# Start-up phase: RMS statistics and scaling of the four token tiles shared between ScalarE and VectorE, filler matmuls on TensorE, and the gate on the first weight loads

A Trainium2 kernel in raw Bass, reviewed for correctness before it was run.

## The reference

~~~python
import math
import jax, jax.numpy as jnp
from jax import lax
import numpy as np
D_MODEL = 1024
BATCH = 1
SEQ = 512
DEPTH = 1
CHUNK = 64
N_LEFT_CHUNKS = 8
BAND = (N_LEFT_CHUNKS + 1) * CHUNK
HEAD_DIM = 64
N_HEADS_A = 8
N_HEADS_B = 8
WIDTH_A = N_HEADS_A * HEAD_DIM
WIDTH_B = N_HEADS_B * HEAD_DIM
POOL_WINDOWS = (2, 4, 8, 16)
N_POOL_GROUPS = len(POOL_WINDOWS)
POOL_GROUP_DIM = D_MODEL // 8
WIDTH_C = N_POOL_GROUPS * POOL_GROUP_DIM
N_BRANCHES = 3
MAX_REL_DIST = 2 * CHUNK
REL_TABLE = MAX_REL_DIST + CHUNK
D_FF = 2816
CONV_WIDTH = 3
Q_BLOCK = 128
EPS = 1e-6
IN_SIZES = (WIDTH_A, WIDTH_A, WIDTH_A, WIDTH_B, WIDTH_B, WIDTH_B, WIDTH_C,
            N_BRANCHES * D_MODEL)
IN_COLS = sum(IN_SIZES)
IN_SPLITS = [int(v) for v in np.cumsum(IN_SIZES)[:-1]]
kernel_name = "hybrid_chunk_causal_gated_branches"
def rms_norm(x, gain):
    xf = x.astype(jnp.float32)
    y = xf * lax.rsqrt(jnp.mean(xf * xf, axis=-1, keepdims=True) + EPS)
    return (y * gain.astype(jnp.float32)).astype(x.dtype)
def chunked_rel_attention(q, k, v, g_q, g_k, rel_bias):
    B, S, H, Dh = q.shape
    nc = S // CHUNK
    q = rms_norm(q, g_q)
    k = rms_norm(k, g_k)
    qc = q.reshape(B, nc, CHUNK, H, Dh)
    pad = ((0, 0), (N_LEFT_CHUNKS, 0), (0, 0), (0, 0), (0, 0))
    kp = jnp.pad(k.reshape(B, nc, CHUNK, H, Dh), pad)
    vp = jnp.pad(v.reshape(B, nc, CHUNK, H, Dh), pad)
    k_band = jnp.concatenate([kp[:, j:j + nc] for j in range(N_LEFT_CHUNKS + 1)], axis=2)
    v_band = jnp.concatenate([vp[:, j:j + nc] for j in range(N_LEFT_CHUNKS + 1)], axis=2)
    logits = jnp.einsum('bcqhd,bckhd->bhcqk', qc, k_band).astype(jnp.float32) / math.sqrt(Dh)
    q_off = jnp.arange(CHUNK)[:, None] + N_LEFT_CHUNKS * CHUNK
    k_off = jnp.arange(BAND)[None, :]
    rel = jnp.clip(q_off - k_off, -(CHUNK - 1), MAX_REL_DIST) + (CHUNK - 1)
    bias = rel_bias.astype(jnp.float32)[:, rel]
    valid = (jnp.arange(nc)[:, None] + k_off // CHUNK - N_LEFT_CHUNKS) >= 0
    logits = jnp.where(valid[None, None, :, None, :], logits + bias[None, :, None], -1e30)
    p = jax.nn.softmax(logits, axis=-1)
    out = jnp.einsum('bhcqk,bckhd->bcqhd', p.astype(v.dtype), v_band)
    return out.reshape(B, S, H * Dh)
def stick_breaking_attention(q, k, v):
    B, S, H, Dh = q.shape
    nb = S // Q_BLOCK
    scale = 1.0 / math.sqrt(Dh)
    qb = q.reshape(B, nb, Q_BLOCK, H, Dh).transpose(1, 0, 2, 3, 4)
    k_pos = jnp.arange(S)
    starts = jnp.arange(nb, dtype=jnp.int32) * Q_BLOCK
    def block(args):
        q_blk, start = args
        z = jnp.einsum('bqhd,bkhd->bhqk', q_blk, k).astype(jnp.float32) * scale
        q_pos = start + jnp.arange(Q_BLOCK)
        before = k_pos[None, :] < q_pos[:, None]
        log_keep = jnp.where(before, jax.nn.log_sigmoid(-z), 0.0)
        tail = lax.cumsum(log_keep, axis=3, reverse=True) - log_keep
        w = jnp.where(before, jnp.exp(jax.nn.log_sigmoid(z) + tail), 0.0)
        return jnp.einsum('bhqk,bkhd->bqhd', w.astype(v.dtype), v)
    out = lax.map(block, (qb, starts))
    return out.transpose(1, 0, 2, 3, 4).reshape(B, S, H * Dh)
def multiscale_pool(u, w_group, scale):
    B, S, _ = u.shape
    uf = u.astype(jnp.float32).reshape(B, S, N_POOL_GROUPS, POOL_GROUP_DIM)
    cs = jnp.pad(jnp.cumsum(uf, axis=1), ((0, 0), (1, 0), (0, 0), (0, 0)))
    t = jnp.arange(S)
    pooled = []
    for g, win in enumerate(POOL_WINDOWS):
        lo = jnp.maximum(t + 1 - win, 0)
        win_sum = cs[:, 1:, g] - cs[:, lo, g]
        count = (t + 1 - lo).astype(jnp.float32)
        pooled.append(win_sum / count[None, :, None])
    pooled = jnp.stack(pooled, axis=2) - uf
    mixed = jnp.einsum('bsgc,gce->bsge', pooled.astype(u.dtype), w_group)
    return mixed.reshape(B, S, WIDTH_C) * scale
def conv_gated_mlp(h, w_up, conv_w, conv_b, w_down):
    S = h.shape[1]
    u = h @ w_up
    up = jnp.pad(u, ((0, 0), (CONV_WIDTH - 1, 0), (0, 0)))
    c = conv_b + conv_w[0] * up[:, 0:S]
    for j in range(1, CONV_WIDTH):
        c = c + conv_w[j] * up[:, j:j + S]
    gate, val = jnp.split(c, 2, axis=-1)
    return (jax.nn.silu(gate) * val) @ w_down
def setup_inputs(seed: int = 0) -> dict:
    key = jax.random.key(seed)
    ks = jax.random.split(key, 20)
    f32 = jnp.float32
    n = lambda k, shape, s: jax.random.normal(k, shape, f32) * s
    L = DEPTH
    return {
        "x": n(ks[0], (BATCH, SEQ, D_MODEL), 1.0),
        "norm_mix": 1.0 + n(ks[1], (L, D_MODEL), 0.05),
        "w_in": n(ks[2], (L, D_MODEL, IN_COLS), D_MODEL ** -0.5),
        "b_gate": n(ks[3], (L, N_BRANCHES * D_MODEL), 0.1),
        "q_norm_a": 1.0 + n(ks[4], (L, HEAD_DIM), 0.05),
        "k_norm_a": 1.0 + n(ks[5], (L, HEAD_DIM), 0.05),
        "rel_bias_a": n(ks[6], (L, N_HEADS_A, REL_TABLE), 0.5),
        "w_pool": n(ks[7], (L, N_POOL_GROUPS, POOL_GROUP_DIM, POOL_GROUP_DIM), POOL_GROUP_DIM ** -0.5),
        "pool_scale": 1.0 + n(ks[8], (L, WIDTH_C), 0.1),
        "w_branch_a": n(ks[9], (L, WIDTH_A, D_MODEL), WIDTH_A ** -0.5),
        "w_branch_b": n(ks[10], (L, WIDTH_B, D_MODEL), WIDTH_B ** -0.5),
        "w_branch_c": n(ks[11], (L, WIDTH_C, D_MODEL), WIDTH_C ** -0.5),
        "w_out": n(ks[12], (L, D_MODEL, D_MODEL), D_MODEL ** -0.5),
        "norm_ffn": 1.0 + n(ks[13], (L, D_MODEL), 0.05),
        "w_up": n(ks[14], (L, D_MODEL, 2 * D_FF), D_MODEL ** -0.5),
        "conv_w": n(ks[15], (L, CONV_WIDTH, 2 * D_FF), CONV_WIDTH ** -0.5),
        "conv_b": n(ks[16], (L, 2 * D_FF), 0.02),
        "w_down": n(ks[17], (L, D_FF, D_MODEL), D_FF ** -0.5),
    }
def reference(x, norm_mix, w_in, b_gate, q_norm_a, k_norm_a, rel_bias_a, w_pool,
              pool_scale, w_branch_a, w_branch_b, w_branch_c, w_out, norm_ffn,
              w_up, conv_w, conv_b, w_down):
    B, S, D = x.shape
    for l in range(DEPTH):
        h = rms_norm(x, norm_mix[l])
        proj = h @ w_in[l]
        q_a, k_a, v_a, q_b, k_b, v_b, u_c, g_logits = jnp.split(proj, IN_SPLITS, axis=-1)
        heads_a = lambda t: t.reshape(B, S, N_HEADS_A, HEAD_DIM)
        heads_b = lambda t: t.reshape(B, S, N_HEADS_B, HEAD_DIM)
        o_a = chunked_rel_attention(heads_a(q_a), heads_a(k_a), heads_a(v_a),
                                    q_norm_a[l], k_norm_a[l], rel_bias_a[l])
        o_b = stick_breaking_attention(heads_b(q_b), heads_b(k_b), heads_b(v_b))
        o_c = multiscale_pool(u_c, w_pool[l], pool_scale[l])
        gates = jax.nn.sigmoid((g_logits + b_gate[l]).astype(jnp.float32)).astype(x.dtype)
        gates = gates.reshape(B, S, N_BRANCHES, D)
        merged = (gates[:, :, 0] * (o_a @ w_branch_a[l])
                  + gates[:, :, 1] * (o_b @ w_branch_b[l])
                  + gates[:, :, 2] * (o_c @ w_branch_c[l]))
        x = x + merged @ w_out[l]
        h2 = rms_norm(x, norm_ffn[l])
        x = x + conv_gated_mlp(h2, w_up[l], conv_w[l], conv_b[l], w_down[l])
    return x
_drawn_inputs = setup_inputs
def setup_inputs(seed=0):
    import zlib
    import numpy as np
    out = dict(_drawn_inputs(seed))
    spreads = {}
    factors = {'q_norm_a': 8.0, 'k_norm_a': 8.0, 'conv_b': 4.229}
    for name, (base, spread) in spreads.items():
        noise = np.random.default_rng([zlib.crc32(name.encode()), seed]).standard_normal(out[name].shape)
        drawn = base * np.exp(spread * noise) if base else spread * noise
        out[name] = __import__('jax').numpy.asarray(drawn.astype(out[name].dtype))
    for name, factor in factors.items():
        out[name] = (out[name] * factor).astype(out[name].dtype)
    return out
~~~

## The kernel before

This version passed the check below.

Parts that the change does not touch are left out, as marked.

~~~python
import concourse.bass as bass
from concourse import mybir
from contextlib import ExitStack
FP32 = mybir.dt.float32
F32R = mybir.dt.float32r
ACT = mybir.ActivationFunctionType
ALU = mybir.AluOpType
P = 128
S = 512
TT = S // P
D = 1024
KD = D // P
HD = 64
PAIRS = 4
WB = 512
KB = WB // P
FF = 2816
KF = FF // P
EPS = 1e-6
REL = 192
REL_ROW = 640
MASKED = -1e30
WINDOWS = (2, 4, 8, 16)
GROUPS = (3, 2, 1, 0)
UNIT = KD * P
Q_A, K_A, V_A, Q_B, K_B, V_B, U_C, GATE = 0, 4, 8, 12, 16, 20, 24, 28
N_QK0 = 0
N_VA = 2
N_VB = 6
N_SLOT = 10
N_MERGE = N_SLOT + 4 * 8 + 2
N_OUT = N_MERGE + 3 * KD
N_UP = N_OUT + KD
N_DOWN = N_UP + 2 * KF
N_END = N_DOWN + KF
S_OFF = (896, 1024, 512, 0)
T_OFF = (0, 512, 1024, 896)
SCORES = 1280
PROJ = (0, 1)
HEAD = (5, 2)
V_A_BANKS = (2, 3, 4, 5)
V_B_BANKS = (6, 7, 0, 1)
PAR_BANK = 6
MIX = 4
def build(nc, x, norm_mix, w_in, b_gate, q_norm_a, k_norm_a, rel_bias_a, w_pool, pool_scale,
          w_branch_a, w_branch_b, w_branch_c, w_out, norm_ffn, w_up, conv_w, conv_b, w_down, out):
    ctx = ExitStack()
    with ctx:
        def sb(name, shape, dt=FP32):
            return ctx.enter_context(nc.sbuf_tensor(name, shape, dt))
        def sem(name):
            return ctx.enter_context(nc.semaphore(name))
        def region(kb, *specs):
            with ExitStack() as scope:
                if kb:
                    scope.enter_context(nc.sbuf_tensor(f"below_{specs[0][0]}", [P, 256 * kb], FP32))
                return [scope.enter_context(nc.sbuf_tensor(n, s, d)) for n, s, d in specs]
# ... lines 58 to 88 left out
        (v_a, v_b, bias_rev, pa1, qk_hi, qk_lo, pt_hi, pt_lo, v_st, pa0, qk_raw, sq, rn, nt, o_sum) = region(
# ... lines 90 to 92 left out
            ("pt_hi", [P, SCORES], F32R), ("pt_lo", [P, SCORES], F32R),
            ("v_st", [P, 2, TT, P], F32R),
            ("pa0", [P, SCORES], FP32),
            ("qk_raw", [P, 2, S], FP32), ("sq", [P, 2, S], FP32), ("rn", [P, 2, S], FP32), ("nt", [P, 2, S], FP32),
            ("o_sum", [P, S], FP32))
        pa = (pa0, pa1)
        keep0, keep1, suffix = region(64 + 59, ("keep0", [P, SCORES], FP32), ("keep1", [P, SCORES], FP32),
                                    ("suffix", [P, SCORES + TT], FP32))
        keep = (keep0, keep1)
        u_pad, = region(64, ("u_pad", [P, 4, 16 + S], FP32))
# ... lines 103 to 112 left out
                                ("act", [P, KF, S], FP32))
        x1, conv_in, conv_out, sg, r_ffn, ffn_t = region(
            76, ("x1", [P, TT, D], FP32), ("conv_in", [P, 4, 2 + S], FP32), ("conv_out", [P, 4, S], FP32),
            ("sg", [P, 2, S], FP32), ("r_ffn", [P, S], FP32), ("ffn_t", [P, 2, S], FP32))
        sq_x1, ss_x1 = region(132, ("sq_x1", [P, 2, S], FP32), ("ss_x1", [P, S], FP32))
        a_hi, a_lo = region(124, ("a_hi", [P, 2, S], F32R), ("a_lo", [P, 2, S], F32R))
        out_sb, = region(92, ("out_sb", [P, 8, S], FP32))
        ps = ctx.enter_context(nc.psum_tensor("ps", [P, 8, S], FP32))
        frow_dram = nc.dram_tensor("rel_bias_rows", (8, REL_ROW), FP32, kind="Internal").ap()
        x_landed = [sem(f"x_landed{t}") for t in range(TT)]
        gmix_landed, gmix_in_psum, gmix_ready = sem("gmix_landed"), sem("gmix_in_psum"), sem("gmix_ready")
        rows_landed, rel_landed, bias_landed, frow_stored = (sem("rows_landed"), sem("rel_landed"),
                                                             sem("bias_landed"), sem("frow_stored"))
        wp_landed = sem("wp_landed")
        xre_landed = [sem("xre_landed0"), sem("xre_landed1")]
        w_landed = [sem("w_landed0"), sem("w_landed1")]
        hi_ready, lo_ready, unit_done = sem("hi_ready"), sem("lo_ready"), sem("unit_done")
        const_step, const_ready, rows_zero = sem("const_step"), sem("const_ready"), sem("rows_zero")
        par_in_psum, par_ready = sem("par_in_psum"), sem("par_ready")
        ssq_done, ln_done, exp0_done, tok_step, rstd_ready = (sem("ssq_done"), sem("ln_done"), sem("exp0_done"),
                                                              sem("tok_step"), sem("rstd_ready"))
        xs_ready, xs_used, h_hi_ready, h_lo_ready = sem("xs_ready"), sem("xs_used"), sem("h_hi_ready"), sem("h_lo_ready")
        frow_step, frow_ready, bias_ready = sem("frow_step"), sem("frow_ready"), sem("bias_ready")
        v_b_half = sem("v_b_half")
        v_stored, v_b_stored = sem("v_stored"), sem("v_b_stored")
        proj_raw, proj_sq = sem("proj_raw"), sem("proj_sq")
        ss_done, ms_done, lnq_done, expq_done, newton_step, rn_ready = (
            sem("ss_done"), sem("ms_done"), sem("lnq_done"), sem("expq_done"), sem("newton_step"), sem("rn_ready"))
        newton_q = sem("newton_q")
        heads_step = sem("heads_step")
        refined, gain_ready = sem("refined"), sem("gain_ready")
        hat_ready, qk_hi_ready, qk_lo_ready = sem("hat_ready"), sem("qk_hi_ready"), sem("qk_lo_ready")
        s_done, negmax_ready, exp_done, recip_done, p_ready = (
            sem("s_done"), sem("negmax_ready"), sem("exp_done"), sem("recip_done"), sem("p_ready"))
        keep_done, beta_done, scan_done = sem("keep_done"), sem("beta_done"), sem("scan_done")
        suffix_init = sem("suffix_init")
        t_done, pt_hi_ready, pt_lo_ready = sem("t_done"), sem("pt_hi_ready"), sem("pt_lo_ready")
        v_hi_ready, v_lo_ready = sem("v_hi_ready"), sem("v_lo_ready")
        pv_done, o_part_ready, o_sum_ready, o_hi_ready, o_lo_ready = (sem("pv_done"), sem("o_part_ready"), sem("o_sum_ready"), sem("o_hi_ready"),
                                                        sem("o_lo_ready"))
        gate_stored = sem("gate_stored")
        u_init, u_stored, win_step, pl_step, pl_ready = (sem("u_init"), sem("u_stored"), sem("win_step"),
                                                         sem("pl_step"), sem("pl_ready"))
# ... lines 156 to 175 left out
        def own(h):
            return slice(HD * h, HD * h + HD)
        def segs():
            return [(qt, S_OFF[qt], P * (qt + 1)) for qt in (3, 2, 1, 0)]
# ... lines 180 to 187 left out
        wu_v = w_up[0].rearrange("(k p) (j c) -> p k j c", p=P, c=P)
        wd_v = w_down[0].rearrange("(k p) (h c) -> p k h c", p=P, h=2)
        out_v = out[0].rearrange("(t p) (h d) -> p t h d", p=P, h=2)
        @block.sync
        def _(sp):
            for t in range(TT):
                sp.dma_start(x_in[:, t, :], xw[:, t, :]).then_inc(x_landed[t], 16)
                if t == 0:
                    sp.dma_start(g_row[:, :], norm_mix[0].rearrange("(k c) -> k c", c=P)).then_inc(gmix_landed, 16)
            def load(n, slot, halves):
                if not (isinstance(n, int) and n < 2):
                    sp.wait_ge(lo_ready, n - 1)
                for i, src in enumerate(halves):
                    k, c = src.shape[1], src.shape[-1]
                    dst = w_raw[:, slot, i * k * c:(i + 1) * k * c].rearrange("p (k c) -> p k c", k=k)
                    sp.dma_start(dst, src).then_inc(w_landed[slot], 16)
            def cols(n, slot, view, j):
                load(n, slot, [view[:, 0:4, j, :], view[:, 4:8, j, :]])
            def values(n0, c0):
                for u in range(4):
                    load(n0 + u, u % 2, [win_c[:, 2 * u + i:2 * u + i + 1, c0:c0 + WB] for i in range(2)])
            cols(N_QK0, 0, win_v, Q_A)
            cols(N_QK0 + 1, 1, win_v, K_A)
            sp.wait_ge(rows_zero, 1)
            for src, (t, c), n in ((conv_w[0, 0], CW0, 44), (conv_w[0, 1], CW1, 44), (b_gate[0], BG, 24),
                                   (norm_ffn[0], GF, 8), (conv_w[0, 2], CW2, 44),
                                   (conv_b[0], CB, 44), (pool_scale[0], PSC, 4)):
                sp.dma_start(rows[c:c + n, t, :], src.rearrange("(r c) -> r c", c=P)).then_inc(rows_landed, 16)
            for src, (t, c) in ((q_norm_a, GQ), (k_norm_a, GK)):
                for i in range(2):
                    sp.dma_start(rows[c:c + 1, t, i * HD:(i + 1) * HD], src[:, :]).then_inc(rows_landed, 16)
            sp.dma_start(frow[:, 1, 0:REL], rel_bias_a[0]).then_inc(rel_landed, 16)
            values(N_VA, V_A * P)
            values(N_VB, V_B * P)
            def slot(s, qj, kj):
                b = N_SLOT + 4 * s
                cols(b, 0, win_v, qj)
                cols(b + 1, 1, win_v, kj)
                cols(b + 2, 0, win_v, GATE + 2 * s)
                cols(b + 3, 1, win_v, GATE + 2 * s + 1)
            slot(0, Q_A + 1, K_A + 1)
            with sp.Fori(1, 3) as s:
                slot(s, s + (Q_A + 1), s + (K_A + 1))
            slot(3, Q_B, K_B)
            with sp.Fori(4, 7) as s:
                slot(s, s + (Q_B - 3), s + (K_B - 3))
            b = N_SLOT + 28
            for i, g in enumerate(GROUPS):
                cols(b + i, i % 2, win_v, U_C + g)
            sp.wait_ge(negmax_ready, 8 * TT)
            sp.dma_start(wp_raw[:, :, :], w_pool[0].rearrange("g c e -> c g e")).then_inc(wp_landed, 16)
            for i in range(2):
                cols(b + 4 + i, i, win_v, GATE + 14 + i)
            sp.wait_ge(p_ready, 16)
            sp.dma_start(x_re[:, :, :], xw[:, 0:2, :]).then_inc(xre_landed[0], 16)
            with sp.Fori(0, KD // 2) as mm:
                for i in range(2):
                    m = mm * 2 + i
                    n = mm * 6 + (N_MERGE + 3 * i)
                    load(n, i, [wa_v[:, :, m, :], wb_v[:, :, m, :]])
                    cols(n + 1, 1 - i, win_v, m + (GATE + 2 * KD))
                    load(n + 2, i, [wc_v[:, 0:2, m, :], wc_v[:, 2:4, m, :]])
            for m in range(4):
                cols(N_OUT + m, m % 2, wo_v, m)
            sp.wait_ge(xre_t_done, 1)
            sp.dma_start(x_re[:, :, :], xw[:, 2:4, :]).then_inc(xre_landed[1], 16)
            with sp.Fori(2, KD // 2) as mm:
                for i in range(2):
# ... lines 256 to 262 left out
            for b8 in range(8):
                sp.wait_ge(out_ready, b8 + 1)
                sp.dma_start(out_v[:, b8 // 2, b8 % 2, :], out_sb[:, b8, :]).then_inc(out_stored, 16)
            sp.wait_ge(out_stored, 8 * 16)
        @block.gpsimd
        def _(pool):
# ... lines 269 to 341 left out
            def x1_sum(m, i):
                pool.wait_ge(x1_sq, m + 1)
                pool.tensor_tensor(ss_x1[:, :], sq_x1[:, (i + 1) % 2, :] if isinstance(m, int) and m == 1
                                   else ss_x1[:, :], sq_x1[:, i, :], ALU.add).then_inc(x1_ss, 1)
            x1_sum(1, 1)
            for m in range(2, 4):
# ... lines 348 to 356 left out
                    pool.wait_ge(sg_ready, j + 1)
                    pool.tensor_tensor(sg[:, i, :], sg[:, i, :], conv_out[:, 2 * i, :], ALU.mult).then_inc(silu_ready, 1)
                    pool.wait_ge(silu_ready, j + 1)
                    pool.wait_ge(conv_done, j * 2 + 2)
                    pool.tensor_tensor(act_sb[:, j, :],
                                       sg[:, i, :], conv_out[:, 2 * i + 1, :], ALU.mult).then_inc(act_ready, 1)
        @block.scalar
        def _(act_e):
            a = act_e
            act = nc.scalar.activation
            def hi(n, slot):
                a.wait_ge(w_landed[slot], ((n // 2 + 1) * 32) if isinstance(n, int) else 0)
                if not (isinstance(n, int) and n < 2):
                    a.wait_ge(unit_done, n - 1)
                act(w_hi[:, slot, :], w_raw[:, slot, :], ACT.Copy).then_inc(hi_ready, 1)
            def hi_at(n, slot, half):
                a.wait_ge(w_landed[slot], half * 32 + 32)
                a.wait_ge(unit_done, n - 1)
                act(w_hi[:, slot, :], w_raw[:, slot, :], ACT.Copy).then_inc(hi_ready, 1)
            a.preload_act_table_set("natural_log_exp_and_others")
            a.wait_ge(const_ready, 1)
            for t in range(TT):
                a.wait_ge(x_landed[t], 16)
                act(squares[:, t, :], x_in[:, t, :], ACT.Square, accum_out=tok[:, 0, t:t + 1]).then_inc(ssq_done, 1)
                a.wait_ge(ssq_done, t + 1)
                act(tok[:, 2, t:t + 1], tok[:, 0, t:t + 1], ACT.Ln, scale=1.0 / D, bias=eps[:, :]).then_inc(ln_done, 1)
                a.wait_ge(ln_done, t + 1)
                act(tok[:, 3, t:t + 1], tok[:, 2, t:t + 1], ACT.Exp, scale=-0.5).then_inc(exp0_done, 1)
            hi(0, 0)
            hi(1, 1)
            a.wait_ge(gmix_ready, 1)
            for k in range(KD):
                a.wait_ge(xs_used, k + 1)
                act(h_hi[:, k, :], ps[:, k, :], ACT.Copy, scale=g_mix[:, k:k + 1]).then_inc(h_hi_ready, 1)
            def after(n):
                hi(n + 2, n % 2)
            def proj_a(t, i, bank, used, prev):
                a.wait_ge(unit_done, used)
                if prev:
                    a.wait_ge(qk_lo_ready, t - 1)
                act(qk_raw[:, i, :], ps[:, bank, :], ACT.Copy).then_inc(proj_raw, 1)
                act(sq[:, i, :], ps[:, bank, :], ACT.Square).then_inc(proj_sq, 1)
            def norms_a(t, bank):
                for i in range(2):
                    a.wait_ge(ss_done, t + (i + 1))
                    act(sq[:, i, :], ps[:, bank + i, :], ACT.Identity, scale=1.0 / HD, bias=eps[:, :])\
                        .then_inc(ms_done, 1)
                for i in range(2):
                    a.wait_ge(ms_done, t + (i + 1))
                    act(rn[:, i, :], sq[:, i, :], ACT.Ln).then_inc(lnq_done, 1)
                for i in range(2):
                    a.wait_ge(lnq_done, t + (i + 1))
                    act(rn[:, i, :], rn[:, i, :], ACT.Exp, scale=-0.5).then_inc(expq_done, 1)
            def hat_hi(t, i):
                a.wait_ge(hat_ready, t + 1)
                act(qk_hi[:, i, :], qk_raw[:, i, :], ACT.Copy).then_inc(qk_hi_ready, 1)
            proj_a(0, 0, 0, N_QK0 + 1, False)
            after(N_QK0)
# ... lines 415 to 422 left out
            after(N_VA + 3)
            act(v_a[:, :, :], ps[:, V_A_BANKS[0]:V_A_BANKS[0] + 4, :], ACT.Copy).then_inc(v_stored, 1)
            for u in range(3):
                after(N_VB + u)
            a.wait_ge(unit_done, N_VB + 4)
            act(v_b[:, 2:4, :], ps[:, V_B_BANKS[2]:V_B_BANKS[2] + 2, :], ACT.Copy).then_inc(v_stored, 1)
            after(N_VB + 3)
            a.wait_ge(par_ready, 1)
            a.wait_ge(v_stored, 2)
            def attn_probs(s, h, branch):
                hh = s * 2 + h
                if branch == "A":
                    for i, (qt, c, n) in enumerate(segs()):
                        a.wait_ge(negmax_ready, hh * 4 + (i + 1))
                        act(pa[h][:, c:c + n], pa[h][:, c:c + n], ACT.Exp, scale=-1.0, bias=hstat[:, h, 0, qt:qt + 1],
                            accum_out=hstat[:, h, 1, qt:qt + 1]).then_inc(exp_done, 1)
                else:
                    a.wait_ge(s_done, s + 1)
                    a.wait_ge(t_done, hh - 1)
                    flat = ps[:, HEAD[h]:HEAD[h] + 3, :].rearrange("p b c -> p (b c)")[:, 0:SCORES]
                    act(keep[h][:, :], flat, ACT.Sigmoid, scale=-0.125).then_inc(keep_done, 1)
                    act(pa[h][:, 0:SCORES], flat, ACT.Sigmoid, scale=0.125).then_inc(beta_done, 1)
            def v_split_hi(s, v, pair, first):
                if not first:
# ... lines 447 to 450 left out
            def pt_split_hi(s, h, first):
# ... lines 452 to 454 left out
                flat = ps[:, HEAD[h]:HEAD[h] + 3, :].rearrange("p b c -> p (b c)")[:, 0:SCORES]
                act(pt_hi[:, :], flat, ACT.Copy).then_inc(pt_hi_ready, 1)
            def o_part(s, h):
                a.wait_ge(pv_done, s * 2 + h + 1)
                if not (isinstance(s, int) and s + h == 0):
                    a.wait_ge(o_lo_ready, s * 2 + h)
                act(o_sum[own(1 - h), :], ps[own(1 - h), HEAD[h], :], ACT.Copy).then_inc(o_part_ready, 1)
            def o_split_hi(s, h):
                a.wait_ge(o_sum_ready, s * 2 + h + 1)
                act(o_hi[own(h), s, :], o_sum[own(h), :], ACT.Copy).then_inc(o_hi_ready, 1)
            def gate_store(g, bank, used):
                a.wait_ge(unit_done, used)
                dst = gates[:, g, :]
                act(dst, ps[:, bank, :], ACT.Identity, bias=pcol(BG, g)).then_inc(gate_stored, 1)
            def slot(s, attn, proj):
                b = s * 4 + N_SLOT
# ... lines 471 to 485 left out
                elif proj == "B":
                    a.wait_ge(unit_done, b + 1)
                    act(qk_hi[:, 0, :], ps[:, PROJ[0], :], ACT.Copy).then_inc(qk_hi_ready, 1)
                if attn == "B":
                    pt_split_hi(s, 0, first)
# ... lines 491 to 494 left out
                elif proj == "B":
                    a.wait_ge(unit_done, b + 2)
                    act(qk_hi[:, 1, :], ps[:, PROJ[1], :], ACT.Copy).then_inc(qk_hi_ready, 1)
                pt_split_hi(s, 1, False)
                hi_at(b + 3, 1, half + 1)
# ... lines 500 to 524 left out
            def u_store(i, bank):
                a.wait_ge(unit_done, b + i + 1)
                if i == 0:
                    a.wait_ge(u_init, 1)
                act(u_pad[:, GROUPS[i], 16:16 + S], ps[:, bank, :], ACT.Copy).then_inc(u_stored, 1)
            u_store(0, PROJ[0])
            pt_split_hi(s, 0, False)
# ... lines 532 to 535 left out
            a.wait_ge(wp_landed, 16)
            act(wp_hi[:, :, :], wp_raw[:, :, :], ACT.Copy).then_inc(wp_hi_ready, 1)
            def pl_hi_split(i):
                a.wait_ge(pl_ready, i + 1)
                if i >= 2:
                    a.wait_ge(mix_done, i - 1)
                act(pl_hi[:, i % 2, :], pl[:, :], ACT.Copy).then_inc(pl_hi_ready, 1)
            def oc_split_hi(i):
                a.wait_ge(mix_done, i + 1)
                g = GROUPS[i]
                act(oc_hi[:, g, :], ps[:, MIX + i, :], ACT.Copy, scale=pcol(PSC, g)).then_inc(oc_hi_ready, 1)
            o_part(s, 0)
            o_split_hi(s, 0)
# ... lines 549 to 566 left out
            with a.Fori(0, KD // 2) as mm:
                for i in range(2):
# ... lines 569 to 577 left out
                    a.wait_ge(unit_done, n + 2)
                    act(mg[:, 3, :], ps[:, 4 * i + 2, :], ACT.Sigmoid, bias=pcol(BG, m + 2 * KD)).then_inc(sig_c, 1)
                    hi_at(n + 4, i, h3 + ((N_MERGE + 3 * i + 4) // 2))
                    a.wait_ge(mg_ready, m + 1)
                    act(m_hi[:, m, :], mg[:, 0, :], ACT.Copy).then_inc(m_hi_ready, 1)
            a.preload_act_table_set("natural_log_exp_and_others")
            def xt_store(half_no):
# ... lines 585 to 589 left out
            def out_tile(m, i, h2):
# ... lines 591 to 595 left out
                hm = h_hi[:, m, :]
                act(hm, x1m, ACT.Copy, scale=pcol(GF, m)).then_inc(h2_hi, 1)
            hi(N_OUT + 2, 0)
            xt_store(0)
# ... lines 600 to 608 left out
            a.wait_ge(x1_total, 1)
            act(ffn_t[:, 0, :], ps[:, 2, :], ACT.Identity, scale=1.0 / D, bias=eps[:, :]).then_inc(x1_ms, 1)
            a.wait_ge(x1_ms, 1)
            act(ffn_t[:, 1, :], ffn_t[:, 0, :], ACT.Ln).then_inc(x1_ln, 1)
            a.wait_ge(x1_ln, 1)
            act(r_ffn[:, :], ffn_t[:, 1, :], ACT.Exp, scale=-0.5).then_inc(x1_exp, 1)
            def x1_store(half_no):
                a.wait_ge(x1n_t_done, half_no + 1)
# ... lines 617 to 621 left out
            def up(jj, first):
                for i in range(2):
                    j = jj * 2 + i
                    n = jj * 4 + (N_UP + 2 * i)
                    for gv in range(2):
# ... lines 627 to 629 left out
                        if not first:
                            a.wait_ge(act_ready, jj * 2 + (i - 1))
                        act(conv_out[:, e, :], conv_in[:, e, 2:2 + S], ACT.Identity, scale=pcol(CW2, j + KF * gv),
                            bias=pcol(CB, j + KF * gv)).then_inc(tap_init, 1)
                    a.wait_ge(conv_done, jj * 4 + (2 * i + 1))
                    act(sg[:, i, :], conv_out[:, 2 * i, :], ACT.Sigmoid).then_inc(sg_ready, 1)
            def a_split(k, slot, first):
                a.wait_ge(act_ready, k + 1)
                if not first:
                    a.wait_ge(unit_done, k + (N_DOWN - 1))
                act(a_hi[:, slot, :], act_sb[:, k, :], ACT.Copy).then_inc(a_hi_ready, 1)
            up(0, True)
            x1_store(1)
            with a.Fori(1, KF // 2 - 1) as jj:
                up(jj, False)
            a_split(0, 0, True)
            a_split(1, 1, True)
            up(KF // 2 - 1, False)
            with a.Fori(0, KF // 2 - 1) as kk:
                for i in range(2):
                    hi_at(kk * 2 + (N_DOWN + i + 2), i, kk + (N_DOWN // 2 + 1))
                    a_split(kk * 2 + (i + 2), i, False)
        @block.vector
        def _(d):
            v = nc.vector
            def lo(n, slot):
                d.wait_ge(hi_ready, n + 1)
                v.tensor_tensor(w_lo[:, slot, :], w_raw[:, slot, :], r32(w_hi[:, slot, :]), ALU.subtract)\
                    .then_inc(lo_ready, 1)
            v.memset(ones_heads[:, :], 0.0).then_inc(heads_step, 1)
            d.wait_ge(heads_step, 1)
            v.memset(ones_heads[0:HD, 0:HD], 1.0)
            v.memset(ones_heads[HD:P, HD:P], 1.0).then_inc(heads_step, 1)
            d.wait_ge(gmix_in_psum, 1)
            v.tensor_copy(g_mix[:, :], ps[:, 0, 0:KD]).then_inc(gmix_ready, 1)
            for t in range(TT):
                ms, r, c = tok[:, 1, t:t + 1], tok[:, 3, t:t + 1], tok[:, 4, t:t + 1]
                d.wait_ge(ssq_done, t + 1)
                v.tensor_scalar(ms, tok[:, 0, t:t + 1], 1.0 / D, EPS, ALU.mult, ALU.add).then_inc(tok_step, 1)
                d.wait_ge(exp0_done, t + 1)
                d.wait_ge(tok_step, 2 * t + 1)
                v.scalar_tensor_tensor(out=c, in0=r, scalar=ms, in1=r, op0=ALU.mult, op1=ALU.mult).then_inc(tok_step, 1)
                d.wait_ge(tok_step, 2 * t + 2)
                v.tensor_scalar(c, c, -0.5, 1.5, ALU.mult, ALU.add).then_inc(rstd_ready, 1)
                d.wait_ge(rstd_ready, t + 1)
                v.tensor_scalar(x_scaled[:, t, :], x_in[:, t, :], r, c, ALU.mult, ALU.mult).then_inc(xs_ready, 1)
            lo(N_QK0, 0)
            d.wait_ge(gmix_ready, 1)
            for k in range(KD):
                d.wait_ge(h_hi_ready, k + 1)
                v.scalar_tensor_tensor(out=h_lo[:, k, :], in0=ps[:, k, :], scalar=g_mix[:, k:k + 1],
                                       in1=r32(h_hi[:, k, :]), op0=ALU.mult, op1=ALU.subtract).then_inc(h_lo_ready, 1)
            d.wait_ge(rel_landed, 16)
            v.tensor_scalar(frow[:, 0, 64:64 + REL], frow[:, 1, 0:REL], 8.0, None, ALU.mult).then_inc(frow_ready, 1)
            d.wait_ge(frow_ready, 1)
            v.tensor_copy(frow[:, 0, 0:64], frow[:, 0, 64:65].to_broadcast([8, 64])).then_inc(frow_ready, 1)
            v.tensor_copy(frow[:, 0, 64 + REL:], frow[:, 0, 63 + REL:64 + REL].to_broadcast([8, REL_ROW - 64 - REL]))\
                .then_inc(frow_ready, 1)
            def newton_half_q(pair):
                d.wait_ge(expq_done, pair * 2 + 1)
                v.tensor_tensor(nt[:, 0, :], rn[:, 0, :], rn[:, 0, :], ALU.mult).then_inc(newton_q, 1)
                d.wait_ge(newton_q, pair * 2 + 1)
                v.tensor_tensor(nt[:, 0, :], nt[:, 0, :], sq[:, 0, :], ALU.mult).then_inc(newton_q, 1)
            def hat(pair, i):
                t = pair * 2 + i
                if i == 0:
                    d.wait_ge(newton_q, t + 2)
                else:
                    d.wait_ge(rn_ready, pair + 1)
                d.wait_ge(proj_raw, t + 1)
                v.scalar_tensor_tensor(out=nt[:, i, :], in0=nt[:, i, :], scalar=-3.0, in1=rn[:, i, :],
                                       op0=ALU.add, op1=ALU.mult).then_inc(refined, 1)
                d.wait_ge(refined, t + 1)
                v.scalar_tensor_tensor(out=qk_raw[:, i, :], in0=qk_raw[:, i, :], scalar=qk_gain[:, i:i + 1],
# ... lines 704 to 712 left out
            d.wait_ge(par_ready, 1)
            v.tensor_scalar(qk_gain[:, :], par[:, GQ[0], GQ[1]:GQ[1] + 2], -0.5, None, ALU.mult).then_inc(gain_ready, 1)
            d.wait_ge(gain_ready, 1)
            lo(N_VA + 1, 1)
# ... lines 717 to 730 left out
            def softmax_logits(s, h):
                for qt, c, n in segs():
                    v.tensor_tensor_reduce(out=pa[h][:, c:c + n], in0=scores_of(h, c, n), in1=bias_rev[:, h, n - 1::-1],
                                           scale=-0.125, scalar=-MASKED, op0=ALU.add, op1=ALU.min,
                                           accum_out=hstat[:, h, 0, qt:qt + 1]).then_inc(negmax_ready, 1)
            def softmax_scale(s, h):
                hh = s * 2 + h
# ... lines 738 to 837 left out
            d.wait_ge(inv_step, 1)
            v.tensor_tensor_scan(inv[:, 1, :], inv[:, 0, :], inv[:, 0, :], 0.0, ALU.add, ALU.bypass).then_inc(inv_step, 1)
            d.wait_ge(inv_step, 2)
            v.reciprocal(inv[:, 2, :], inv[:, 1, :]).then_inc(inv_step, 1)
# ... lines 842 to 879 left out
            def merge(mm, i, first):
# ... lines 881 to 891 left out
                d.wait_ge(mg_step, m * 3 + 1)
                v.tensor_tensor(mg[:, 0, :], mg[:, 0, :], mg[:, 1, :], ALU.add).then_inc(mg_step, 1)
                lo(n + 3, 1 - i)
                d.wait_ge(sig_c, m + 1)
                d.wait_ge(unit_done, n + 3)
                v.tensor_tensor(mg[:, 2, :], ps[:, bank + 3, :], mg[:, 3, :], ALU.mult).then_inc(mg_step, 1)
                d.wait_ge(mg_step, m * 3 + 3)
                v.tensor_tensor(mg[:, 0, :], mg[:, 0, :], mg[:, 2, :], ALU.add).then_inc(mg_ready, 1)
                lo(n + 4, i)
                d.wait_ge(m_hi_ready, m + 1)
# ... lines 902 to 908 left out
            def out_tile(m, bank):
                d.wait_ge(unit_done, m + (N_OUT + 1))
                at = m
                v.tensor_tensor(x1_t[:, at, :], ps[:, bank, :], x_t[:, at, :], ALU.add).then_inc(x1_ready, 1)
            def h2_split_lo(m):
                d.wait_ge(h2_hi, m + 1)
# ... lines 915 to 937 left out
            d.wait_ge(ffn_step, 2)
            v.tensor_scalar(ffn_t[:, 1, :], ffn_t[:, 1, :], -0.5, 1.5, ALU.mult, ALU.add).then_inc(ffn_step, 1)
            d.wait_ge(ffn_step, 3)
            v.tensor_tensor(r_ffn[:, :], r_ffn[:, :], ffn_t[:, 1, :], ALU.mult).then_inc(r_ready, 1)
# ... lines 942 to 944 left out
            def taps(jj, i, gv):
# ... lines 946 to 948 left out
                v.scalar_tensor_tensor(out=conv_out[:, e, :], in0=conv_in[:, e, 1:1 + S], scalar=pcol(CW1, j + KF * gv),
                                       in1=conv_out[:, e, :], op0=ALU.mult, op1=ALU.add).then_inc(tap1_done, 1)
                d.wait_ge(tap1_done, count)
                v.scalar_tensor_tensor(out=conv_out[:, e, :], in0=conv_in[:, e, 0:S], scalar=pcol(CW0, j + KF * gv),
                                       in1=conv_out[:, e, :], op0=ALU.mult, op1=ALU.add).then_inc(conv_done, 1)
            def up(jj):
                for i in range(2):
# ... lines 956 to 976 left out
            for b8 in range(8):
                d.wait_ge(bank_done, b8 + 1)
                h = b8 % 2
                v.tensor_tensor(out_sb[:, b8, :], ps[:, b8, :], x1[:, b8 // 2, h * S:h * S + S], ALU.add)\
                    .then_inc(out_ready, 1)
        @block.tensor
        def _(pe):
            mm3 = nc.tensor.matmul
            def product(dst, l_hi, l_lo, r_hi, r_lo, start, stop, **kw):
                mm3(dst, l_hi, r_lo, start=start, stop=False, **kw)
                mm3(dst, l_hi, r_hi, start=False, stop=False, **kw)
                return mm3(dst, l_lo, r_hi, start=False, stop=stop, **kw)
            def tile_of(n, slot, bank, channels_ready=None, midway=None):
                pe.wait_ge(lo_ready, n + 1)
                for k in range(KD):
                    c = slice(k * P, k * P + P)
                    if channels_ready is not None:
                        pe.wait_ge(channels_ready, k + 1)
                    if midway is not None and k == KD // 2:
                        midway()
                    last = product(ps[:, bank, :], w_hi[:, slot, c], w_lo[:, slot, c], h_hi[:, k, :], h_lo[:, k, :],
                                   k == 0, k == KD - 1)
                last.then_inc(unit_done, 1)
            pe.wait_ge(const_ready, 1)
            pe.wait_ge(gmix_landed, 16)
            nc.tensor.transpose(ps[:, 0, 0:KD], g_row[:, :], ident[0:KD, 0:KD]).then_inc(gmix_in_psum, 1)
            pe.wait_ge(gmix_ready, 1)
            for t in range(TT):
                pe.wait_ge(xs_ready, t + 1)
                for k in range(KD):
                    last = nc.tensor.transpose(ps[:, k, t * P:t * P + P], x_scaled[:, t, k * P:k * P + P], ident[:, :])
                    if t == TT - 1:
                        last.then_inc(xs_used, 1)
            tile_of(N_QK0, 0, PROJ[0], channels_ready=h_lo_ready)
            tile_of(N_QK0 + 1, 1, PROJ[1])
            pe.wait_ge(rows_landed, 11 * 16)
            for t in range(2):
                last = nc.tensor.transpose(ps[:, PAR_BANK, t * P:t * P + P], rows[:, t, :], ident[:, :])
            last.then_inc(par_in_psum, 1)
            def values(n0, banks, u):
                pe.wait_ge(lo_ready, n0 + u + 1)
                for kk in range(2):
                    k = 2 * u + kk
                    for t in range(TT):
                        c = slice(kk * WB, kk * WB + WB)
                        tk = slice(t * P, t * P + P)
                        last = product(ps[:, banks[t], :], h_hi[:, k, tk], h_lo[:, k, tk], w_hi[:, u % 2, c],
                                       w_lo[:, u % 2, c], k == 0, k == KD - 1)
                        if n0 == N_VB and k == KD - 1 and t == 1:
                            last.then_inc(v_b_half, 1)
                last.then_inc(unit_done, 1)
            def sumsq(t, i, bank):
                pe.wait_ge(proj_sq, t + 1)
                mm3(ps[:, bank, :], ones_heads[:, :], sq[:, i, :], start=True, stop=True).then_inc(ss_done, 1)
            values(N_VA, V_A_BANKS, 0)
            pe.wait_ge(par_ready, 1)
# ... lines 1033 to 1039 left out
            def scores(s, attn):
                for qt, c, n in segs():
                    q = slice(qt * P, qt * P + P)
                    dst = [ps[:, HEAD[h]:HEAD[h] + 3, :].rearrange("p b c -> p (b c)")[:, c:c + n] for h in range(2)]
                    for i, (a_q, a_k) in enumerate(((qk_hi, qk_lo), (qk_lo, qk_hi), (qk_hi, qk_hi))):
                        for h in range(2):
                            r = slice(HD * h, HD * h + HD)
# ... lines 1047 to 1111 left out
            def mix(i):
                g = GROUPS[i]
                pe.wait_ge(pl_lo_ready, i + 1)
                product(ps[:, MIX + i, :], wp_hi[:, g, :], wp_lo[:, g, :], pl_hi[:, i % 2, :], pl_lo[:, i % 2, :],
                        True, True).then_inc(mix_done, 1)
            pe.wait_ge(wp_lo_ready, 1)
            pe.wait_ge(o_sum_ready, 15)
# ... lines 1119 to 1159 left out
            def x_half(half_no):
# ... lines 1161 to 1167 left out
                last.then_inc(xre_t_done, 1)
            def out_tile(n, slot, bank, channels_ready=None):
                pe.wait_ge(lo_ready, n + 1)
                for k in range(KD):
# ... lines 1172 to 1194 left out
            def x1_sum_channels():
                pe.wait_ge(x1_ss, KD - 1)
                mm3(ps[:, 2, :], ones_all[:, :], ss_x1[:, :], start=True, stop=True).then_inc(x1_total, 1)
            x1_back(0)
            def up(jj, first):
# ... lines 1200 to 1241 left out
_INS = ["x", "norm_mix", "w_in", "b_gate", "q_norm_a", "k_norm_a", "rel_bias_a", "w_pool", "pool_scale",
        "w_branch_a", "w_branch_b", "w_branch_c", "w_out", "norm_ffn", "w_up", "conv_w", "conv_b", "w_down"]
def kernel(**inputs):
# ... lines 1245 to 1250 left out
    for name in _INS:
        a = _np.ascontiguousarray(inputs[name])
        arrays[f"in_{name}_dram"] = a
        args.append(nc.dram_tensor(f"in_{name}_dram", a.shape, _mybir.dt.from_np(a.dtype), kind="ExternalInput").ap())
    args.append(nc.dram_tensor("out_0_dram", (1, S, D), _mybir.dt.float32, kind="ExternalOutput").ap())
# ... lines 1256 to 1259 left out
~~~

## The change

The change shortens the time until the first projection starts. VectorE computes the sum of squares of token tile 2, and ScalarE scales tile 3. Tiles 2 and 3 share one Ln, Exp and Newton pass, and the refined reciprocal root is folded into a single per-token scale. TensorE runs small matmuls on `ones_heads` while it would otherwise wait, so that its clock is already up when the transposes and projections begin. The first weight loads are held until x tile 1 has landed, so that the token tiles get the DMA engines first.

~~~diff
--- before.py
+++ after.py
@@ -130,9 +130,9 @@
         const_step, const_ready, rows_zero = sem("const_step"), sem("const_ready"), sem("rows_zero")
         par_in_psum, par_ready = sem("par_in_psum"), sem("par_ready")
         ssq_done, ln_done, exp0_done, tok_step, rstd_ready = (sem("ssq_done"), sem("ln_done"), sem("exp0_done"),
                                                               sem("tok_step"), sem("rstd_ready"))
-        xs_ready, xs_used, h_hi_ready, h_lo_ready = sem("xs_ready"), sem("xs_used"), sem("h_hi_ready"), sem("h_lo_ready")
+        xs_ready, xs_last, ssq_dve, xs_used, h_hi_ready, h_lo_ready = sem("xs_ready"), sem("xs_last"), sem("ssq_dve"), sem("xs_used"), sem("h_hi_ready"), sem("h_lo_ready")
         frow_step, frow_ready, bias_ready = sem("frow_step"), sem("frow_ready"), sem("bias_ready")
         v_b_half = sem("v_b_half")
         v_stored, v_b_stored = sem("v_stored"), sem("v_b_stored")
         proj_raw, proj_sq = sem("proj_raw"), sem("proj_sq")
@@ -205,8 +205,9 @@
                 load(n, slot, [view[:, 0:4, j, :], view[:, 4:8, j, :]])
             def values(n0, c0):
                 for u in range(4):
                     load(n0 + u, u % 2, [win_c[:, 2 * u + i:2 * u + i + 1, c0:c0 + WB] for i in range(2)])
+            sp.wait_ge(x_landed[1], 16)
             cols(N_QK0, 0, win_v, Q_A)
             cols(N_QK0 + 1, 1, win_v, K_A)
             sp.wait_ge(rows_zero, 1)
             for src, (t, c), n in ((conv_w[0, 0], CW0, 44), (conv_w[0, 1], CW1, 44), (b_gate[0], BG, 24),
@@ -374,15 +375,25 @@
                 a.wait_ge(unit_done, n - 1)
                 act(w_hi[:, slot, :], w_raw[:, slot, :], ACT.Copy).then_inc(hi_ready, 1)
             a.preload_act_table_set("natural_log_exp_and_others")
             a.wait_ge(const_ready, 1)
-            for t in range(TT):
+            def token_squares(t):
                 a.wait_ge(x_landed[t], 16)
                 act(squares[:, t, :], x_in[:, t, :], ACT.Square, accum_out=tok[:, 0, t:t + 1]).then_inc(ssq_done, 1)
+            def token_rsqrt(i, cols):
+                act(tok[:, 2, cols], tok[:, 0, cols], ACT.Ln, scale=1.0 / D, bias=eps[:, :]).then_inc(ln_done, 1)
+                a.wait_ge(ln_done, i + 1)
+                act(tok[:, 3, cols], tok[:, 2, cols], ACT.Exp, scale=-0.5).then_inc(exp0_done, 1)
+            for t in range(2):
+                token_squares(t)
                 a.wait_ge(ssq_done, t + 1)
-                act(tok[:, 2, t:t + 1], tok[:, 0, t:t + 1], ACT.Ln, scale=1.0 / D, bias=eps[:, :]).then_inc(ln_done, 1)
-                a.wait_ge(ln_done, t + 1)
-                act(tok[:, 3, t:t + 1], tok[:, 2, t:t + 1], ACT.Exp, scale=-0.5).then_inc(exp0_done, 1)
+                token_rsqrt(t, slice(t, t + 1))
+            token_squares(3)
+            a.wait_ge(ssq_done, 3)
+            a.wait_ge(ssq_dve, 1)
+            token_rsqrt(2, slice(2, 4))
+            a.wait_ge(rstd_ready, 3)
+            act(x_scaled[:, 3, :], x_in[:, 3, :], ACT.Copy, scale=tok[:, 4, 3:4]).then_inc(xs_last, 1)
             hi(0, 0)
             hi(1, 1)
             a.wait_ge(gmix_ready, 1)
             for k in range(KD):
@@ -661,19 +672,34 @@
             v.memset(ones_heads[0:HD, 0:HD], 1.0)
             v.memset(ones_heads[HD:P, HD:P], 1.0).then_inc(heads_step, 1)
             d.wait_ge(gmix_in_psum, 1)
             v.tensor_copy(g_mix[:, :], ps[:, 0, 0:KD]).then_inc(gmix_ready, 1)
-            for t in range(TT):
-                ms, r, c = tok[:, 1, t:t + 1], tok[:, 3, t:t + 1], tok[:, 4, t:t + 1]
-                d.wait_ge(ssq_done, t + 1)
-                v.tensor_scalar(ms, tok[:, 0, t:t + 1], 1.0 / D, EPS, ALU.mult, ALU.add).then_inc(tok_step, 1)
-                d.wait_ge(exp0_done, t + 1)
-                d.wait_ge(tok_step, 2 * t + 1)
-                v.scalar_tensor_tensor(out=c, in0=r, scalar=ms, in1=r, op0=ALU.mult, op1=ALU.mult).then_inc(tok_step, 1)
-                d.wait_ge(tok_step, 2 * t + 2)
-                v.tensor_scalar(c, c, -0.5, 1.5, ALU.mult, ALU.add).then_inc(rstd_ready, 1)
-                d.wait_ge(rstd_ready, t + 1)
-                v.tensor_scalar(x_scaled[:, t, :], x_in[:, t, :], r, c, ALU.mult, ALU.mult).then_inc(xs_ready, 1)
+            def token_newton(i, cols):
+                ms, r, c = tok[:, 1, cols], tok[:, 3, cols], tok[:, 4, cols]
+                v.tensor_scalar(ms, tok[:, 0, cols], -0.5 / D, -0.5 * EPS, ALU.mult, ALU.add).then_inc(tok_step, 1)
+                d.wait_ge(exp0_done, i + 1)
+                d.wait_ge(tok_step, 3 * i + 1)
+                v.tensor_tensor(c, r, r, ALU.mult).then_inc(tok_step, 1)
+                d.wait_ge(tok_step, 3 * i + 2)
+                v.tensor_tensor(c, c, ms, ALU.mult).then_inc(tok_step, 1)
+                d.wait_ge(tok_step, 3 * i + 3)
+                v.scalar_tensor_tensor(out=c, in0=c, scalar=1.5, in1=r, op0=ALU.add, op1=ALU.mult).then_inc(rstd_ready, 1)
+                d.wait_ge(rstd_ready, i + 1)
+            def token_scaled(t):
+                v.tensor_scalar(x_scaled[:, t, :], x_in[:, t, :], tok[:, 4, t:t + 1], None, ALU.mult).then_inc(xs_ready, 1)
+            d.wait_ge(ssq_done, 1)
+            token_newton(0, slice(0, 1))
+            token_scaled(0)
+            d.wait_ge(x_landed[2], 16)
+            v.tensor_tensor_reduce(out=squares[:, 2, :], in0=x_in[:, 2, :], in1=x_in[:, 2, :], scale=1.0, scalar=0.0,
+                                   op0=ALU.mult, op1=ALU.add, accum_out=tok[:, 0, 2:3]).then_inc(ssq_dve, 1)
+            d.wait_ge(ssq_done, 2)
+            token_newton(1, slice(1, 2))
+            token_scaled(1)
+            d.wait_ge(ssq_done, 3)
+            d.wait_ge(ssq_dve, 1)
+            token_newton(2, slice(2, 4))
+            token_scaled(2)
             lo(N_QK0, 0)
             d.wait_ge(gmix_ready, 1)
             for k in range(KD):
                 d.wait_ge(h_hi_ready, k + 1)
@@ -996,14 +1022,23 @@
                         midway()
                     last = product(ps[:, bank, :], w_hi[:, slot, c], w_lo[:, slot, c], h_hi[:, k, :], h_lo[:, k, :],
                                    k == 0, k == KD - 1)
                 last.then_inc(unit_done, 1)
+            def keep_warm(n):
+                for _ in range(n):
+                    mm3(ps[:, KD - 1, S - P:S], ones_heads[:, :], ones_heads[:, :], start=True, stop=True)
+            pe.wait_ge(heads_step, 2)
+            keep_warm(6)
             pe.wait_ge(const_ready, 1)
             pe.wait_ge(gmix_landed, 16)
             nc.tensor.transpose(ps[:, 0, 0:KD], g_row[:, :], ident[0:KD, 0:KD]).then_inc(gmix_in_psum, 1)
             pe.wait_ge(gmix_ready, 1)
-            for t in range(TT):
-                pe.wait_ge(xs_ready, t + 1)
+            for t, spare in enumerate((9, 8, 3, 0)):
+                keep_warm(spare)
+                if t < TT - 1:
+                    pe.wait_ge(xs_ready, t + 1)
+                else:
+                    pe.wait_ge(xs_last, 1)
                 for k in range(KD):
                     last = nc.tensor.transpose(ps[:, k, t * P:t * P + P], x_scaled[:, t, k * P:k * P + P], ident[:, :])
                     if t == TT - 1:
                         last.then_inc(xs_used, 1)
~~~

## The check

The check is the build for the chip, then a run in the instruction-level simulator with its race detector on. The run must end, and the outputs must be finite and agree with the reference within bounds. The ways it can end:

A. it passes
B. a data race: two accesses to the same memory (SBUF, PSUM or DRAM) that nothing orders, a PSUM bank conflict among them
C. a semaphore race: a wait that different increments can meet, or an increment or clear that is not ordered with a wait and can change what the wait sees
D. deadlock or hang: instructions wait on each other for ever, whether the build finds the cycle, the simulator stops, or the run times out
E. NaN or inf turns up in an output or on the way
F. wrong values: finite, but they differ from the reference by more than the check allows
G. a read of memory that was never written or still holds another tile's data, or an access out of bounds
H. the build refuses the kernel: no space, an operand or instruction that the hardware rules do not allow, or a check of the builder such as low-precision accumulation
I. the chip stops the program with an error

## The review, before the run

**PSUM under the filler matmuls (least trusted).** `keep_warm` writes `ps[:, KD - 1, S - P:S]`, which is bank 7, columns 384 to 511.
- The transposes of tiles 0 to 2 use columns 0 to 383 of that bank. `start=True` clears bits and leaves data alone, so those results survive.
- Tile 3 overwrites columns 384 to 511, with no filler after it (`spare` is 0).
- Transposes overwrite rather than add. The old code already transposed tile 0 over the `g_mix` result in `ps[:, 0, 0:KD]`.
- VectorE's only early PSUM read is bank 0, and TensorE waits for `gmix_ready` after it. ScalarE first reads PSUM after `xs_used`, which follows the last filler. No other engine meets bank 7.
- The repeated writes to one region are all by TensorE with no semaphore between them. The Trainium skill's TensorE page says matmuls complete in program order, and the existing accumulations rely on the same.

**`ones_heads`.** TensorE now reads it early, behind `pe.wait_ge(heads_step, 2)`. The middle memset has no increment of its own, but the third follows it on VectorE and carries the second increment. Nothing visible writes the tensor afterwards. Both operands are the same tensor, so dtypes match.

**Counts.**
- `ssq_done`: ScalarE increments for tiles 0, 1, 3, in order. The waits are 1, 2, 3.
- `ssq_dve`: one increment, waited for by both ScalarE and VectorE.
- `ln_done`, `exp0_done`, `rstd_ready`: three each, with waits up to 3.
- `tok_step`: three per pass, with waits 1–3, 4–6, 7–9.
- `xs_ready`: three, with waits 1, 2, 3. Tile 3 uses `xs_last`, 1.
- `xs_used`: still eight.

A left-out line that waits for 4 on `ssq_done` or `xs_ready` would hang. All visible users are in the rewritten code.

**Cycles.** ScalarE waits for `ssq_dve`, which needs `x_landed[2]` and VectorE's tile 0 work. That work needs `exp0_done` 1, which ScalarE issues before it blocks. ScalarE then waits for `rstd_ready` 3, which needs `exp0_done` 3, already issued. The SP wait on `x_landed[1]` follows all four x DMAs. No cycle.

**`tok`.** ScalarE reads columns 2:4 of row 0 after `ssq_done` 3 and `ssq_dve` 1. VectorE reads them after the same two waits. Each step of the in-place Newton pass waits for the previous one. The scale in row 4 is read after `rstd_ready` on both engines.

**`x_in`, `x_scaled`, `squares`.**
- VectorE reads tiles 0 and 1 behind `ssq_done`, which follows ScalarE's waits on the DMAs, and tile 2 behind `x_landed[2]`. ScalarE waits for tile 3 itself.
- TensorE reads tile 3 of `x_scaled` after `xs_last`.
- If another tensor later reuses these bytes, ScalarE is ordered after VectorE's `squares[:, 2, :]` write by `ssq_dve`. VectorE is ordered after ScalarE's last `x_in` read, because `lo(N_QK0, 0)` needs `hi_ready`, issued after the tile 3 scaling.

**Operands.** `tensor_tensor_reduce` is already used with `scale` multiplying and `scalar` seeding the reduction. With 1.0, 0.0, mult and add it gives the sum of squares. Its two inputs are the same SBUF slice, so they start in the same quadrant. Copy with a per-partition scale is already used for `h_hi`. Two more semaphores look affordable.

**Numerics.** `ms` holds −0.5(mean + eps). The pass gives (r²·ms + 1.5)·r, the Newton step for the reciprocal root. The old code applied r and the correction separately, so only fp32 rounding changes.

**Uninitialised reads.** Every `tok` cell is written before it is read. The filler outputs are never read before tile 3 overwrites them.

Chances: A 88%, B 5%, C 1%, D 2%, E 0.5%, F 1%, G 0.5%, H 1.5%, I 0.5%.

Forecast: A.

## The result

The version passed the check. It also gave the right result on a Trainium2 chip.

## Which parts matter

Each of these was run through the same check:

- the change without its part at lines 378 to 384 (from `for t in range(TT):`) of the kernel before: failed with a data race ("RaceCondition: Single-core race (core 0) / WRITE(squares) without proper synchronization with prior op WRITE(squares) which is DVE instruction #10, but this WRITE is only synchronized with DVE instructions through #0. / Prior Instruction I-1866 : DVE TENSOR_TENSOR_REDUCE wait:S[x_landed2]>=16 out=[dt.float32@squares_set+2048:[[4096, 128], [1, 1024]], dt.float32@tok_set+2:[[24, 128], [1, 1]]] in=[dt.float32@x_in_set+2048:[[4096, 128], [1, 1024]], dt.float32@x_in_set+2048:[[4096, 128], [1, 1024]], 0, 1] isa_opcode=174 verify=True op_name=TENSOR_TENSOR_REDU")
- the change without its part at lines 665 to 675 (from `for t in range(TT):`) of the kernel before: read memory that it had not written, or went out of bounds ("RuntimeError: Attempt to read data for sbuf tensor tok (id: 19) accessed memory that's uninitialized")

## Why

**Tile 2's sum of squares has one writer.** ScalarE squares tiles 0, 1 and 3. VectorE's `tensor_tensor_reduce` writes `squares[:, 2, :]` and `tok[:, 0, 2:3]`. Both left-out runs bear on this division.

With ScalarE's old loop kept, ScalarE squares all four tiles. Its write of tile 2 and VectorE's write then have nothing between them, and the detector reports that pair on `squares`. That variant would also never increment `xs_last`, but the race came first.

With VectorE's old loop kept, nobody computes tile 2's sum. The old loop's trip t = 2 waits for `ssq_done` 3. In ScalarE's new order the third increment belongs to tile 3, so `v.tensor_scalar(ms, tok[:, 0, t:t + 1], ...)` reads column 2 unwritten. ScalarE's Ln over `slice(2, 4)` cannot be the reader, since it sits behind `ssq_dve`, which that variant never increments. The message names `tok` but not the instruction; this placing comes from the counts.

**`ssq_done` no longer means "tile t is summed".** Its third increment means tile 3. Both engines therefore add `wait_ge(ssq_dve, 1)` before reading columns 2:4. Dropping ScalarE's wait would leave its read of column 2 unordered against the other engine (not run).

**The shared pass and the hand-over back.** `token_newton` makes three `tok_step` increments and one `rstd_ready` per pass. Its waits are `3 * i + 1` to `3 * i + 3`, which is 1 to 9 over three passes. Each in-place step on `c` waits for the one before. ScalarE scales tile 3 behind `a.wait_ge(rstd_ready, 3)`, and TensorE's last trip waits for `xs_last`.

There is no cycle. ScalarE issues `exp0_done` 3 before it waits for `rstd_ready` 3. VectorE's reduction comes after pass 0 in code order, and pass 0 needs from ScalarE `ssq_done` 1 and `exp0_done` 1, both of which ScalarE issues before its `ssq_dve` wait.

**Numbers.** `ms` is −0.5·(mean + eps), so `c` ends as (r²·ms + 1.5)·r, the refined reciprocal root. `token_scaled` and ScalarE's Copy multiply by `tok[:, 4, ...]` alone. Leaving the old factor `r` in the scaling would have applied it twice (not run).

**Filler matmuls.** They write bank 7, columns 384 to 511, the part that tile 3's transposes fill. In every trip `keep_warm(spare)` precedes the transposes, so no filler follows tile 3. Tiles 0 to 2 of that bank lie in columns 0 to 383. The Trainium skill's PSUM page says a first matmul clears the written-bits over the bank and not the data, so those columns keep their values. Fillers on columns 0 to 127 after the first trip would have destroyed tile 0's transposes for k = 7 (not run). ScalarE's first PSUM reads wait for `xs_used`, which only tile 3's transposes increment. VectorE's early read is in bank 0.

**`ones_heads`.** `pe.wait_ge(heads_step, 2)` covers the last memset. The middle one carries no increment and is covered only by VectorE's order. The check accepted this.

**Not settled.** No run leaves out the fillers, the `heads_step` wait, or the SP wait on `x_landed[1]`. The check gives no times, so whether the start-up became shorter is not shown.

## On a chip

This version gave the right result on a Trainium2 chip, so values are not in doubt for that run; whether the fillers raise TensorE's clock is left open, and nothing shown measures it. The Trainium skill's VectorE page says a per-partition statistic used as the scalar operand of the next VectorE instruction, with no semaphore between them, was read stale on the chip; the code closes this with waits such as `d.wait_ge(rstd_ready, i + 1)`.

## The review in hindsight

The forecast was right. The deciding steps were the counts, "`ssq_done`: ScalarE increments for tiles 0, 1, 3, in order", together with the `tok` paragraph: columns 2:4 are read after both `ssq_done` 3 and `ssq_dve` 1. The two left-out runs failed in just this division of work between the engines, whose waits the review had traced on both engines.

The place it trusted least, the filler region in bank 7, held for the reasons given, with one detail that is true but is not the reason. "Tile 3 overwrites columns 384 to 511, with no filler after it (`spare` is 0)" gives the zero as the reason. `keep_warm(spare)` stands before the transposes in each trip, so a filler count above zero for tile 3 would also be overwritten. The order inside the trip is what protects the data.

## What to carry to other kernels

When one item of a loop moves to another engine, change both engines together: keeping one side's old loop gave two unordered writers here, and keeping the other side's left a cell that nobody wrote. After such a move, recount what each value of an old semaphore stands for; here the third `ssq_done` came to mean tile 3, and tile 2 got a semaphore of its own. For filler matmuls in a PSUM bank in use, check that their columns are overwritten, not added to, before any read; that columns already filled lie outside them; that no accumulation group is open in the bank, since a starting matmul clears the bank's written-bits though not its data; and that no other engine reads or writes the bank meanwhile.
